# Earlier fetch and split of the next stage's first weight tile at the end of each feed-forward stage

A Trainium2 kernel in raw Bass, reviewed for correctness before it was run.

## The reference

~~~python
import jax, jax.numpy as jnp
from jax import lax
import numpy as np
D_MODEL = 1024
BATCH = 1
SEQ = 256
DEPTH = 2
N_A_LAYERS = DEPTH // 2
N_B_LAYERS = DEPTH - N_A_LAYERS
POOL_WINDOWS = (2, 4, 8, 16)
N_POOL_GROUPS = len(POOL_WINDOWS)
POOL_GROUP = D_MODEL // N_POOL_GROUPS
N_HEADS = 16
QK_NOPE_DIM = 128
QK_ROPE_DIM = 64
QK_DIM = QK_NOPE_DIM + QK_ROPE_DIM
V_DIM = 128
Q_LORA_RANK = 256
KV_LORA_RANK = 128
ROPE_THETA = 10000.0
Q_BLOCK = 128
D_FF = 2816
RMS_EPS = 1e-6
def rmsnorm(x, g):
    xf = x.astype(jnp.float32)
    y = xf * lax.rsqrt(jnp.mean(xf * xf, axis=-1, keepdims=True) + RMS_EPS)
    return (y * g.astype(jnp.float32)).astype(x.dtype)
def swiglu(u, wg, wu, wd):
    return (jax.nn.silu(u @ wg) * (u @ wu)) @ wd
def rope_tables(seq):
    pos = jnp.arange(seq, dtype=jnp.float32)
    inv_freq = ROPE_THETA ** (-jnp.arange(0, QK_ROPE_DIM, 2, dtype=jnp.float32) / QK_ROPE_DIM)
    ang = pos[:, None] * inv_freq[None, :]
    return jnp.cos(ang), jnp.sin(ang)
def apply_rope(x, cos, sin):
    half = x.shape[-1] // 2
    x1, x2 = x[..., :half], x[..., half:]
    c, s = cos.astype(x.dtype), sin.astype(x.dtype)
    return jnp.concatenate([x1 * c - x2 * s, x1 * s + x2 * c], axis=-1)
def pool_mixer(u, w_groups, scale):
    B, S, D = u.shape
    uf = u.astype(jnp.float32)
    c = jnp.cumsum(uf, axis=1)
    count = jnp.arange(1, S + 1, dtype=jnp.float32)[None, :, None]
    outs = []
    for g, w in enumerate(POOL_WINDOWS):
        sl = slice(g * POOL_GROUP, (g + 1) * POOL_GROUP)
        cg = c[..., sl]
        lag = jnp.pad(cg, ((0, 0), (w, 0), (0, 0)))[:, :S]
        mean = (cg - lag) / jnp.minimum(count, float(w))
        outs.append(mean - uf[..., sl])
    y = jnp.stack(outs, axis=2).astype(u.dtype)
    z = jnp.einsum('bsgc,gcd->bsgd', y, w_groups).reshape(B, S, D)
    return z * scale
def mla_shared_kv(h, kv_in_norm, w_dkv, ckv_norm, w_uk, w_uv, cos, sin):
    u = rmsnorm(h, kv_in_norm)
    kv_a = u @ w_dkv
    c_kv = rmsnorm(kv_a[..., :KV_LORA_RANK], ckv_norm)
    k_rope = apply_rope(kv_a[..., KV_LORA_RANK:], cos[None], sin[None])
    k_nope = jnp.einsum('bsr,rhd->bshd', c_kv, w_uk)
    v = jnp.einsum('bsr,rhd->bshd', c_kv, w_uv)
    return k_nope, k_rope, v
def mla_attention(u, q_lora_norm, w_dq, w_uq, w_o, k_nope, k_rope, v, cos, sin):
    B, S, _ = u.shape
    cq = rmsnorm(u @ w_dq, q_lora_norm)
    q = jnp.einsum('bsr,rhd->bshd', cq, w_uq)
    q_nope = q[..., :QK_NOPE_DIM]
    q_rope = apply_rope(q[..., QK_NOPE_DIM:], cos[None, :, None], sin[None, :, None])
    nblk = S // Q_BLOCK
    qn = q_nope.reshape(B, nblk, Q_BLOCK, N_HEADS, QK_NOPE_DIM).transpose(1, 0, 2, 3, 4)
    qr = q_rope.reshape(B, nblk, Q_BLOCK, N_HEADS, QK_ROPE_DIM).transpose(1, 0, 2, 3, 4)
    scale = QK_DIM ** -0.5
    key_pos = jnp.arange(S)
    def block(args):
        i, qn_b, qr_b = args
        s = (jnp.einsum('bqhd,bkhd->bhqk', qn_b, k_nope)
             + jnp.einsum('bqhr,bkr->bhqk', qr_b, k_rope))
        s = s.astype(jnp.float32) * scale
        q_pos = i * Q_BLOCK + jnp.arange(Q_BLOCK)
        mask = key_pos[None, :] <= q_pos[:, None]
        s = jnp.where(mask[None, None], s, -jnp.inf)
        p = jax.nn.softmax(s, axis=-1).astype(v.dtype)
        return jnp.einsum('bhqk,bkhd->bqhd', p, v)
    o = lax.map(block, (jnp.arange(nblk), qn, qr))
    o = o.transpose(1, 0, 2, 3, 4).reshape(B, S, N_HEADS * V_DIM)
    return o @ w_o
def first_inputs(seed: int = 0) -> dict:
    key = jax.random.key(seed)
    ks = jax.random.split(key, 32)
    f32 = jnp.float32
    def w(k, shape, fan_in):
        return jax.random.normal(k, shape, f32) * (fan_in ** -0.5)
    def gain(k, shape):
        return 1.0 + 0.02 * jax.random.normal(k, shape, f32)
    D, F, G, Dg = D_MODEL, D_FF, N_POOL_GROUPS, POOL_GROUP
    return {
        "x": jax.random.normal(ks[0], (BATCH, SEQ, D), f32),
        "ffn_pre_norm": gain(ks[1], (DEPTH, D)),
        "ffn_pre_wg": w(ks[2], (DEPTH, D, F), D),
        "ffn_pre_wu": w(ks[3], (DEPTH, D, F), D),
        "ffn_pre_wd": w(ks[4], (DEPTH, F, D), F),
        "mix_norm": gain(ks[5], (DEPTH, D)),
        "ffn_post_norm": gain(ks[6], (DEPTH, D)),
        "ffn_post_wg": w(ks[7], (DEPTH, D, F), D),
        "ffn_post_wu": w(ks[8], (DEPTH, D, F), D),
        "ffn_post_wd": w(ks[9], (DEPTH, F, D), F),
        "pool_w": w(ks[10], (N_A_LAYERS, G, Dg, Dg), Dg),
        "pool_scale": gain(ks[11], (N_A_LAYERS, D)),
        "kv_in_norm": gain(ks[12], (D,)),
        "w_dkv": w(ks[13], (D, KV_LORA_RANK + QK_ROPE_DIM), D),
        "ckv_norm": gain(ks[14], (KV_LORA_RANK,)),
        "w_uk": w(ks[15], (KV_LORA_RANK, N_HEADS, QK_NOPE_DIM), KV_LORA_RANK),
        "w_uv": w(ks[16], (KV_LORA_RANK, N_HEADS, V_DIM), KV_LORA_RANK),
        "q_lora_norm": gain(ks[17], (N_B_LAYERS, Q_LORA_RANK)),
        "w_dq": w(ks[18], (N_B_LAYERS, D, Q_LORA_RANK), D),
        "w_uq": w(ks[19], (N_B_LAYERS, Q_LORA_RANK, N_HEADS, QK_DIM), Q_LORA_RANK),
        "w_o": w(ks[20], (N_B_LAYERS, N_HEADS * V_DIM, D), N_HEADS * V_DIM),
        "final_norm": gain(ks[21], (D,)),
    }
def first_block(x, ffn_pre_norm, ffn_pre_wg, ffn_pre_wu, ffn_pre_wd, mix_norm,
              ffn_post_norm, ffn_post_wg, ffn_post_wu, ffn_post_wd,
              pool_w, pool_scale, kv_in_norm, w_dkv, ckv_norm, w_uk, w_uv,
              q_lora_norm, w_dq, w_uq, w_o, final_norm):
    S = x.shape[1]
    cos, sin = rope_tables(S)
    h = x
    k_nope = k_rope = v = None
    for l in range(DEPTH):
        h = h + 0.5 * swiglu(rmsnorm(h, ffn_pre_norm[l]), ffn_pre_wg[l], ffn_pre_wu[l], ffn_pre_wd[l])
        u = rmsnorm(h, mix_norm[l])
        if l < N_A_LAYERS:
            h = h + pool_mixer(u, pool_w[l], pool_scale[l])
        else:
            j = l - N_A_LAYERS
            h = h + mla_attention(u, q_lora_norm[j], w_dq[j], w_uq[j], w_o[j],
                                  k_nope, k_rope, v, cos, sin)
        h = h + 0.5 * swiglu(rmsnorm(h, ffn_post_norm[l]), ffn_post_wg[l], ffn_post_wu[l], ffn_post_wd[l])
        if l == N_A_LAYERS - 1:
            k_nope, k_rope, v = mla_shared_kv(h, kv_in_norm, w_dkv, ckv_norm, w_uk, w_uv, cos, sin)
    return rmsnorm(h, final_norm)
N_EVEN = (DEPTH + 1) // 2
N_ODD = DEPTH // 2
N_NORMS = 6
D_FF_2 = ((8 * D_MODEL // 3 + 127) // 128) * 128
FFN_RES = 0.5
SB_HEADS = 8
SB_HEAD_DIM = 64
SB_WIDTH = SB_HEADS * SB_HEAD_DIM
SB_BLOCK = 128
CONV_CH = D_MODEL // 2
CONV_WIDTH = 31
EVEN_IN = 3 * SB_WIDTH + 2 * CONV_CH
EVEN_OUT = SB_WIDTH + CONV_CH
GLA_HEADS = 4
GLA_KEY = D_MODEL // 2
GLA_VAL = D_MODEL
GLA_DK = GLA_KEY // GLA_HEADS
GLA_DV = GLA_VAL // GLA_HEADS
GATE_RANK = 16
GATE_TAU = 16.0
GLA_CHUNK = 64
ODD_IN = 2 * GLA_KEY + 2 * GLA_VAL + GATE_RANK
NORM_EPS = 1e-6
def rms_norm(x, g):
    xf = x.astype(jnp.float32)
    y = xf * lax.rsqrt(jnp.mean(xf * xf, axis=-1, keepdims=True) + NORM_EPS)
    return (y * g.astype(jnp.float32)).astype(x.dtype)
def layer_norm(x, g, b):
    xf = x.astype(jnp.float32)
    mu = jnp.mean(xf, axis=-1, keepdims=True)
    var = jnp.mean(jnp.square(xf - mu), axis=-1, keepdims=True)
    y = (xf - mu) * lax.rsqrt(var + NORM_EPS)
    return (y * g.astype(jnp.float32) + b.astype(jnp.float32)).astype(x.dtype)
def swiglu_2(x, w_in, w_out):
    a, b = jnp.split(x @ w_in, 2, axis=-1)
    return (jax.nn.silu(a) * b) @ w_out
def split_heads(t, n):
    B, S, W = t.shape
    return t.reshape(B, S, n, W // n).transpose(0, 2, 1, 3)
def merge_heads(t):
    B, H, S, d = t.shape
    return t.transpose(0, 2, 1, 3).reshape(B, S, H * d)
def stick_breaking_attention(q, k, v):
    B, H, S, Dh = q.shape
    scale = Dh ** -0.5
    outs = []
    for i in range(S // SB_BLOCK):
        t0, t1 = i * SB_BLOCK, (i + 1) * SB_BLOCK
        qb = q[:, :, t0:t1]
        kb = k[:, :, :t1]
        vb = v[:, :, :t1]
        z = jnp.einsum('bhqd,bhkd->bhqk', qb, kb).astype(jnp.float32) * scale
        mask = jnp.arange(t1)[None, :] < jnp.arange(t0, t1)[:, None]
        log_1m = jnp.where(mask, jax.nn.log_sigmoid(-z), 0.0)
        rest = lax.cumsum(log_1m, axis=3, reverse=True) - log_1m
        w = jnp.where(mask, jnp.exp(jax.nn.log_sigmoid(z) + rest), 0.0)
        outs.append(jnp.einsum('bhqk,bhkd->bhqd', w.astype(vb.dtype), vb))
    return jnp.concatenate(outs, axis=2)
def causal_depthwise_conv(x, w, b):
    K, C = w.shape
    xp = jnp.pad(x, ((0, 0), (K - 1, 0), (0, 0)))
    y = lax.conv_general_dilated(
        xp, w[:, None, :].astype(x.dtype), window_strides=(1,), padding='VALID',
        dimension_numbers=('NWC', 'WIO', 'NWC'), feature_group_count=C)
    return y + b.astype(x.dtype)
def even_mixer(h, w_in, w_out, dw_w, dw_b, ln_g, ln_b):
    proj = h @ w_in
    q, k, v, u, gate = jnp.split(
        proj, [SB_WIDTH, 2 * SB_WIDTH, 3 * SB_WIDTH, 3 * SB_WIDTH + CONV_CH], axis=-1)
    a_out = merge_heads(stick_breaking_attention(
        split_heads(q, SB_HEADS), split_heads(k, SB_HEADS), split_heads(v, SB_HEADS)))
    c = u * jax.nn.sigmoid(gate)
    c = causal_depthwise_conv(c, dw_w, dw_b)
    c = jax.nn.silu(layer_norm(c, ln_g, ln_b))
    return jnp.concatenate([a_out.astype(h.dtype), c], axis=-1) @ w_out
def gla_chunked(q, k, v, g):
    B, H, S, dk = q.shape
    dv = v.shape[-1]
    N = S // GLA_CHUNK
    def to_chunks(t):
        return t.reshape(B, H, N, GLA_CHUNK, t.shape[-1]).transpose(2, 0, 1, 3, 4)
    mask = jnp.tril(jnp.ones((GLA_CHUNK, GLA_CHUNK), dtype=bool))
    def step(state, inp):
        qc, kc, vc, gc = inp
        b = jnp.cumsum(gc, axis=2)
        inter = jnp.einsum('bhtk,bhkv->bhtv', qc * jnp.exp(b), state)
        diff = b[:, :, :, None, :] - b[:, :, None, :, :]
        decay = jnp.exp(jnp.where(mask[:, :, None], diff, -jnp.inf))
        scores = jnp.einsum('bhtk,bhsk,bhtsk->bhts', qc, kc, decay)
        out = inter + jnp.einsum('bhts,bhsv->bhtv', scores, vc)
        b_last = b[:, :, -1, :]
        state = jnp.exp(b_last)[..., None] * state + jnp.einsum(
            'bhsk,bhsv->bhkv', kc * jnp.exp(b_last[:, :, None, :] - b), vc)
        return state, out
    init = jnp.zeros((B, H, dk, dv), jnp.float32)
    _, o = lax.scan(step, init, (to_chunks(q), to_chunks(k), to_chunks(v), to_chunks(g)))
    return o.transpose(1, 2, 0, 3, 4).reshape(B, H, S, dv)
def odd_mixer(h, w_in, w_gate, b_gate, norm_g, w_out):
    proj = h @ w_in
    q, k, v, r, g_lr = jnp.split(
        proj, [GLA_KEY, 2 * GLA_KEY, 2 * GLA_KEY + GLA_VAL, 2 * GLA_KEY + 2 * GLA_VAL], axis=-1)
    g = jax.nn.log_sigmoid((g_lr @ w_gate + b_gate).astype(jnp.float32)) / GATE_TAU
    f32 = jnp.float32
    qh = split_heads(q, GLA_HEADS).astype(f32) * (GLA_DK ** -0.5)
    kh = split_heads(k, GLA_HEADS).astype(f32)
    vh = split_heads(v, GLA_HEADS).astype(f32)
    gh = split_heads(g, GLA_HEADS)
    o = gla_chunked(qh, kh, vh, gh)
    o = merge_heads(rms_norm(o, norm_g)).astype(h.dtype)
    return (o * jax.nn.silu(r)) @ w_out
def second_inputs(seed: int = 0) -> dict:
    key = jax.random.key(seed)
    ks = jax.random.split(key, 20)
    f32 = jnp.float32
    def w(k, shape, fan_in):
        return jax.random.normal(k, shape, f32) * (fan_in ** -0.5)
    return {
        "x": jax.random.normal(ks[0], (BATCH, SEQ, D_MODEL), f32),
        "norm_g": 1.0 + 0.05 * jax.random.normal(ks[1], (DEPTH, N_NORMS, D_MODEL), f32),
        "ffn1_w_in": w(ks[2], (DEPTH, D_MODEL, 2 * D_FF_2), D_MODEL),
        "ffn1_w_out": w(ks[3], (DEPTH, D_FF_2, D_MODEL), D_FF_2),
        "ffn2_w_in": w(ks[4], (DEPTH, D_MODEL, 2 * D_FF_2), D_MODEL),
        "ffn2_w_out": w(ks[5], (DEPTH, D_FF_2, D_MODEL), D_FF_2),
        "hyb_w_in": w(ks[6], (N_EVEN, D_MODEL, EVEN_IN), D_MODEL),
        "hyb_w_out": w(ks[7], (N_EVEN, EVEN_OUT, D_MODEL), EVEN_OUT),
        "conv_dw_w": w(ks[8], (N_EVEN, CONV_WIDTH, CONV_CH), CONV_WIDTH),
        "conv_dw_b": 0.02 * jax.random.normal(ks[9], (N_EVEN, CONV_CH), f32),
        "conv_ln_g": 1.0 + 0.05 * jax.random.normal(ks[10], (N_EVEN, CONV_CH), f32),
        "conv_ln_b": 0.02 * jax.random.normal(ks[11], (N_EVEN, CONV_CH), f32),
        "gla_w_in": w(ks[12], (N_ODD, D_MODEL, ODD_IN), D_MODEL),
        "gla_w_gate": w(ks[13], (N_ODD, GATE_RANK, GLA_KEY), GATE_RANK),
        "gla_b_gate": 0.02 * jax.random.normal(ks[14], (N_ODD, GLA_KEY), f32),
        "gla_norm_g": 1.0 + 0.05 * jax.random.normal(ks[15], (N_ODD, GLA_DV), f32),
        "gla_w_out": w(ks[16], (N_ODD, GLA_VAL, D_MODEL), GLA_VAL),
    }
def second_block(x, norm_g, ffn1_w_in, ffn1_w_out, ffn2_w_in, ffn2_w_out,
              hyb_w_in, hyb_w_out, conv_dw_w, conv_dw_b, conv_ln_g, conv_ln_b,
              gla_w_in, gla_w_gate, gla_b_gate, gla_norm_g, gla_w_out):
    h = x
    for l in range(DEPTH):
        g = norm_g[l]
        f = swiglu_2(rms_norm(h, g[0]), ffn1_w_in[l], ffn1_w_out[l])
        h = h + FFN_RES * rms_norm(f, g[1])
        hn = rms_norm(h, g[2])
        if l % 2 == 0:
            e = l // 2
            m = even_mixer(hn, hyb_w_in[e], hyb_w_out[e], conv_dw_w[e], conv_dw_b[e],
                           conv_ln_g[e], conv_ln_b[e])
        else:
            o = l // 2
            m = odd_mixer(hn, gla_w_in[o], gla_w_gate[o], gla_b_gate[o], gla_norm_g[o],
                          gla_w_out[o])
        h = h + rms_norm(m, g[3])
        f = swiglu_2(rms_norm(h, g[4]), ffn2_w_in[l], ffn2_w_out[l])
        h = h + FFN_RES * rms_norm(f, g[5])
    return h
def setup_inputs(seed=0):
    out = dict(first_inputs(seed))
    for name, value in second_inputs(seed + 1).items():
        if name != "x":
            out[name + "_2"] = value
    return out
def reference(
    x, ffn_pre_norm, ffn_pre_wg, ffn_pre_wu, ffn_pre_wd, mix_norm, ffn_post_norm, ffn_post_wg,
    ffn_post_wu, ffn_post_wd, pool_w, pool_scale, kv_in_norm, w_dkv, ckv_norm, w_uk, w_uv,
    q_lora_norm, w_dq, w_uq, w_o, final_norm, norm_g_2, ffn1_w_in_2, ffn1_w_out_2, ffn2_w_in_2,
    ffn2_w_out_2, hyb_w_in_2, hyb_w_out_2, conv_dw_w_2, conv_dw_b_2, conv_ln_g_2, conv_ln_b_2,
    gla_w_in_2, gla_w_gate_2, gla_b_gate_2, gla_norm_g_2, gla_w_out_2,
):
    x = first_block(
        x, ffn_pre_norm, ffn_pre_wg, ffn_pre_wu, ffn_pre_wd, mix_norm, ffn_post_norm,
        ffn_post_wg, ffn_post_wu, ffn_post_wd, pool_w, pool_scale, kv_in_norm, w_dkv, ckv_norm,
        w_uk, w_uv, q_lora_norm, w_dq, w_uq, w_o, final_norm,
    )
    return second_block(
        x, norm_g_2, ffn1_w_in_2, ffn1_w_out_2, ffn2_w_in_2, ffn2_w_out_2, hyb_w_in_2,
        hyb_w_out_2, conv_dw_w_2, conv_dw_b_2, conv_ln_g_2, conv_ln_b_2, gla_w_in_2,
        gla_w_gate_2, gla_b_gate_2, gla_norm_g_2, gla_w_out_2,
    )
_drawn_inputs = setup_inputs
def setup_inputs(seed=0):
    import zlib
    import numpy as np
    out = dict(_drawn_inputs(seed))
    spreads = {}
    factors = {'ffn_pre_norm': 2.786,
     'ffn_post_norm': 3.488,
     'kv_in_norm': 7.073,
     'ckv_norm': 7.119,
     'q_lora_norm': 8.0,
     'conv_ln_b_2': 3.471,
     'gla_b_gate_2': 8.0}
    for name, (base, spread) in spreads.items():
        noise = np.random.default_rng([zlib.crc32(name.encode()), seed]).standard_normal(out[name].shape)
        drawn = base * np.exp(spread * noise) if base else spread * noise
        out[name] = __import__('jax').numpy.asarray(drawn.astype(out[name].dtype))
    for name, factor in factors.items():
        out[name] = (out[name] * factor).astype(out[name].dtype)
    return out
~~~

## The kernel before

This version passed the check below.

Parts that the change does not touch are left out, as marked.

~~~python
import concourse.bass as bass
from concourse import mybir
from contextlib import ExitStack
P = 128
TOKENS, D, F = 256, 1024, 2816
TT = TOKENS // P
KD = D // P
NF = F // P
HEADS, ROPE, NOPE = 16, 64, 128
GROUP = 4
SB_PAIRS = 4
CONV_W, CONV_TILES = 31, 4
PE_TAPS = (0, 3, 3, 3)
POOL_REACH = P + 16
PAIRS = 9
ROWS_LEFT = NF - 2 * PAIRS
GLA_HEADS, GLA_DV = 4, 256
LEVELS = 7
EPS = 1e-6
QK_SCALE = float(NOPE + ROPE) ** -0.5
STAGES = (("ffn", 0), ("pool", 0), ("ffn", 1), ("kv", 0), ("ffn", 2), ("mla", 0), ("ffn", 3), ("final", 0),
          ("ffn", 4), ("hyb", 0), ("ffn", 5), ("ffn", 6), ("gla", 0), ("ffn", 7))
A_TILES = {"ffn": NF, "pool": 1, "kv": 2, "mla": 13, "final": 0, "hyb": 14, "gla": 16}
B_TILES = {"ffn": NF, "mla": 4, "gla": 1}
PRE_GAINS = ("ffn0", "pool", "ffn1", "kv", "ffn2", "mla", "ffn3", "ffn4", "hyb", "ffn5", "ffn6", "gla", "ffn7")
COL = {name: KD * i for i, name in enumerate(PRE_GAINS)}
# ... lines 27 to 31 left out
NCOL = _at
SCALED = ("kv", "hyb")
ROW_USERS = ("pool", "final", "ffn4", "hyb", "ffn5", "ffn6", "gla", "ffn7")
def stage_plan(stages):
    plan, at = [], dict(a=0, b=0, update=0, norm=0, square=0, xt=0, ffn=0, row=0, y=0, scaled=0, deferred=0, turned=0,
                        halves=0)
    for kind, i in stages:
        name = kind + str(i) if kind == "ffn" else kind
        second = kind in ("hyb", "gla") or (kind == "ffn" and i >= 4)
        reuse = bool(plan) and plan[-1]["kind"] == "kv"
        late = kind == "ffn" and not reuse
        raw = late or kind in ("mla", "gla")
        mixers = [p["kind"] for p in plan if p["kind"] != "final"]
        ahead = bool(mixers) and mixers[-1] == "ffn"
        before = plan[-1] if plan else None
        crossed = bool(before) and before["second"] and raw
        early = raw and bool(before) and not crossed and before["kind"] in ("ffn", "mla")
        opened = late and bool(plan)
        halved = opened and not second and not ahead
        s = dict(at, kind=kind, i=i, name=name, second=second, reuse=reuse, late=late, raw=raw, ahead=ahead,
# ... lines 52 to 55 left out
        if kind == "mla":
            s["norm"] = plan[0]["norm"]
        s["norm_mid"] = at["norm"] + rooted
        s["gates"] = NF * at["deferred"] + at["ffn"] - at["deferred"]
        s["norm_post"] = s["norm_mid"] + mid
        s["square_mid"] = at["square"] + pre * (1 if late else 2)
        s["square_post"] = s["square_mid"] + (0 if kind == "kv" else mid)
        plan.append(s)
        at["a"] += A_TILES[kind]
        at["b"] += B_TILES.get(kind, 0)
        at["norm"] += rooted + mid + (2 if second else 0)
        at["square"] = s["square_post"] + (4 if second else 0)
        at["xt"] += kind != "final" and not reuse
        at["turned"] += kind != "final" and not reuse
        at["ffn"] += kind == "ffn"
        at["row"] += name in ROW_USERS
        at["update"] += kind != "kv"
        at["y"] += kind not in ("kv", "final")
        at["scaled"] += 0 if kind == "final" or reuse or raw else 3 if kind in SCALED else 2
        at["deferred"] += late
        at["halves"] += halved or kind == "gla"
    return plan, at
def build(nc, wa, wb, x, cols_in, rows_in, ident_in, trig_in, pool_in, penal_in, sb_in, gla_in, gate_in, taps_in,
          out, stages=STAGES):
    f32, f32r = mybir.dt.float32, mybir.dt.float32r
    ALU, ACT, AX = mybir.AluOpType, mybir.ActivationFunctionType, mybir.AxisListType
    plan, total = stage_plan(stages)
    NA, NB, NORMS = total["a"], total["b"], total["norm"] + 2
    kinds = [s["kind"] for s in plan]
    ctx = ExitStack()
    with ctx:
        def sb(name, shape, dt=f32):
            return ctx.enter_context(nc.sbuf_tensor(name, shape, dt))
        def sem(name):
            return ctx.enter_context(nc.semaphore(name))
# ... lines 91 to 129 left out
        X = ctx.enter_context(nc.psum_tensor("X", [P, 4, 512], f32))
        Y = ctx.enter_context(nc.psum_tensor("Y", [P, 4, 512], f32))
# ... lines 132 to 282 left out
        GLA_ORDER = ((0, 0), (1, 0), (0, 1), (1, 1), (2, 0), (2, 1), (3, 0), (3, 1))
# ... lines 284 to 325 left out
            w = COL["conv_w"] + CONV_W * c + j
            return s_pad[:, c, j:j + TOKENS], cols[:, w:w + 1]
        block = ctx.enter_context(nc.Block())
        def oh(i):
            return xh[:, i, :] if i < 8 else oh2[:, i - 8, :]
        def ol(i):
            return xl[:, i, :] if i < 8 else ol2[:, i - 8, :]
        def loads(n, p):
            return 8 * (n - p) + 16
        def bank_view(tile, *dims):
            names = "abcd"[:len(dims)]
            spec = "p (" + " ".join(names) + ") -> p " + " ".join(names)
            return tile[:, :].rearrange(spec, **dict(zip(names, dims)))
        def wait_y(engine, s, t, half=1):
            engine.wait_ge(y_part, 4 * s["y"] + 2 * t + half + 1)
        def wait_h(engine, s, t, half=1):
            if s["update"] == 0:
                engine.wait_ge(x_loaded[t], 16)
            else:
                place = 2 * half + t if s["crossed"] else 2 * t + half
                engine.wait_ge(h_done, 4 * (s["update"] - 1) + place + 1)
        def wait_h_all(engine, s):
            engine.wait_ge(h_done, 4 * s["update"])
        HALF = [slice(0, 512), slice(512, 1024)]
        HEAD_AFTER = (0, 3, 5, 7)
        @block.sync
        def _(sp):
            def load_A(n, p, first=False):
                if not first:
                    sp.wait_ge(a_lo, n - 1)
                sp.dma_start(rawA[p][:, :], wa[n]).then_inc(a_loaded[p], 16)
            def load_B(n, p, first=False):
                if not first:
                    sp.wait_ge(b_lo, n - 1)
                sp.dma_start(rawB[p], wb[n]).then_inc(b_loaded[p], 16)
            sp.dma_start(ident[:, :], ident_in).then_inc(ident_loaded, 16)
            sp.dma_start(cols[:, 0:KD], cols_in[:, 0:KD]).then_inc(gain_loaded, 16)
            for t in range(TT):
                sp.dma_start(h[:, t, :], x[t]).then_inc(x_loaded[t], 16)
            sp.dma_start(rawA[0][:, 0:512], wa[0][:, 0:512]).then_inc(head_loaded[0], 16)
            sp.dma_start(rawA[0][:, 512:D], wa[0][:, 512:D]).then_inc(head_loaded[1], 16)
            sp.dma_start(rawA[0][:, D:2 * D], wa[0][:, D:2 * D]).then_inc(a_loaded[0], 16)
            for s in plan:
                a, b = s["a"], s["b"]
                if s["kind"] == "ffn":
                    pairs = PAIRS * s["ffn"]
                    if a:
                        load_A(a, a % 2)
                    load_A(a + 1, (a + 1) % 2, first=not a)
                    load_B(b, b % 2, first=not a)
                    if not a:
                        sp.dma_start(cols[:, KD:NCOL], cols_in[:, KD:NCOL]).then_inc(const_loaded, 16)
                    load_B(b + 1, (b + 1) % 2, first=not a)
                    load_A(a + 2, a % 2)
                    def pair_loads(j):
                        load_A(a + 1 + 2 * j, (a + 1) % 2)
                        load_A(a + 2 + 2 * j, a % 2)
                        sp.wait_ge(w_sum_done, pairs + j)
                        sp.wait_ge(b_lo, b + 2 * j)
                        for p in range(2):
                            sp.dma_start(rawB[(b + p) % 2], wb[b + p + 2 * j]).then_inc(b_loaded[(b + p) % 2], 16)
                    for j in range(1, PAIRS + 1):
                        pair_loads(j)
                    load_A(a + NF - 1, (a + NF - 1) % 2)
                    load_B(b + NF - 2, b % 2)
                    load_B(b + NF - 1, (b + 1) % 2)
                elif s["kind"] == "mla":
                    load_A(a, a % 2)
                    for g in range(4):
                        load_A(a + 1 + g, (a + 1 + g) % 2)
                        load_B(b + g, (b + g) % 2)
                    for n in range(a + 5, a + 13):
                        load_A(n, n % 2)
                elif s["kind"] == "gla":
                    for n in range(a, a + 16):
                        load_A(n, n % 2)
                        if n == a:
                            load_B(b, b % 2)
                else:
                    for n in range(a, a + A_TILES[s["kind"]]):
                        load_A(n, n % 2)
            sp.wait_ge(h_done, 4 * (total["update"] - 1) + 2)
            sp.dma_start(out[0], h[:, 0, :]).then_inc(out_done, 16)
            for half in range(2):
                sp.wait_ge(h_done, 4 * (total["update"] - 1) + 3 + half)
                sp.dma_start(out[1][:, HALF[half]], h[:, 1, HALF[half]]).then_inc(out_done, 16)
            sp.wait_ge(out_done, 48)
        @block.gpsimd
        def _(pool):
            nc.gpsimd.memset(minus_half[:, :], -0.5).then_inc(half_set, 1)
            nc.gpsimd.memset(flag[:, 0:1], 0.0).then_inc(a_free, 2)
            nc.gpsimd.memset(flag[:, 1:2], 0.0).then_inc(b_free, 2)
            pool.wait_ge(half_set, 1)
            def load_row(r):
                user = [s for s in plan if s["name"] == ROW_USERS[r]]
                if not user:
                    return
                if r >= 2:
                    before = [s for s in plan if s["name"] == ROW_USERS[r - 2]][0]
                    pool.wait_ge(h_done, 4 * before["update"] + 4)
                pool.dma_start(row_gain[r % 2][:, :], rows_in[r:r + 1, :].partition_broadcast(P)
                               ).then_inc(row_loaded[r % 2], 16)
            pending, eps_taken, sums_taken = [], [0], [0]
            for s in plan:
                def power(n):
                    nc.gpsimd.tensor_tensor(rstd[:, n:n + 1], ms_eps[:, n:n + 1], minus_half[:, :],
                                            ALU.pow).then_inc(rstd_done, 1)
                def powers(lo, hi):
                    for n in range(lo, hi):
                        eps_taken[0] += 1
                        pool.wait_ge(eps_done, eps_taken[0])
                        power(n)
                def sum_power(n, square, eps=EPS):
                    sums_taken[0] += 1
                    pool.wait_ge(ms_done, square)
                    nc.gpsimd.tensor_scalar(ms_eps[:, n:n + 1], ms[:, n, 0:1], ms[:, n, 1:2], eps, ALU.add, ALU.add
                                            ).then_inc(sum_eps, 1)
                    pool.wait_ge(sum_eps, sums_taken[0])
                    power(n)
                before_mixer = {"ffn1": ("mla",), "final": ("hyb",), "ffn5": ("gla",)}.get(s["name"], ())
                if s["late"]:
                    n = s["norm"]
# ... lines 448 to 451 left out
                    else:
                        pool.wait_ge(rstd_done, n + 2)
                        nc.gpsimd.tensor_scalar(half_root[:, :], rstd[:, n:n + 2], 0.5, None, ALU.mult
                                                ).then_inc(token_factor, 1)
                elif not s["reuse"] and s["kind"] != "mla":
                    sum_power(s["norm"], s["square"] + 2)
                    if s["kind"] == "pool" or s["raw"]:
                        sum_power(s["norm"] + 1, s["square"] + 4)
                    else:
# ... lines 461 to 489 left out
                if s["kind"] == "kv":
                    n = s["norm_mid"]
                    pool.wait_ge(kv_eps, 1)
                    nc.gpsimd.tensor_tensor(rstd[:, n:n + TT], ms_eps[:, n:n + TT],
                                            minus_half.broadcast_to([P, TT]), ALU.pow).then_inc(rstd_done, TT)
                elif s["kind"] == "hyb":
                    n = s["norm_mid"]
                    pool.wait_ge(ln_eps, 1)
                    nc.gpsimd.tensor_tensor(rstd[:, n:n + TT], ms_eps[:, n:n + TT],
                                            minus_half.broadcast_to([P, TT]), ALU.pow).then_inc(rstd_done, TT)
                elif s["kind"] == "gla":
                    n = s["norm"]
                    pool.wait_ge(rstd_done, n + TT)
# ... lines 503 to 531 left out
        def _(act):
# ... lines 533 to 537 left out
            def split_A(n, p, part=None):
                if isinstance(n, int) and n >= NA:
                    return
                if part != 1 or isinstance(n, int) and n == 0:
                    act.wait_ge(a_loaded[p], loads(n, p))
                    act.wait_ge(a_free, n + 1)
                    if isinstance(n, int) and plan[1]["kind"] == "pool" and n == plan[1]["a"]:
                        act.wait_ge(pool_weighted, 1)
                cut = slice(0, 2 * D) if part is None else slice(D * part, D * part + D)
# ... lines 547 to 577 left out
            def xt_hi(s, gain, ks=range(KD)):
                pooled = s["kind"] == "pool"
                slot = pool_slot if pooled else x_slot
                for k in ks:
                    act.wait_ge(xt_psum, KD * s["turned"] + (k + 1 if k < 4 or pooled else KD))
                    if k >= 6 and not pooled:
                        act.wait_ge(xl_done, KD * s["xt"] + k - 1)
# ... lines 585 to 603 left out
            def ffn(s):
                a, b, e = s["a"], s["b"], NF * s["ffn"]
                taken = (NF - 1) * s["ffn"]
                warm(ACT.Silu)
                if a == 0:
# ... lines 609 to 613 left out
                if s["halved"]:
                    wait_h(act, s, 0)
                    token_square(0)
                elif s["reuse"]:
                    split_A(a + 1, (a + 1) % 2, 0).then_inc(lead_hi, 1)
                    split_A(a + 1, (a + 1) % 2, 1)
                elif a and not s["ahead"]:
                    split_A(a + 1, (a + 1) % 2)
                if not s["reuse"]:
# ... lines 623 to 626 left out
                if s["halved"]:
                    split_A(a + 1, (a + 1) % 2, 0).then_inc(half_hi, 1)
                    token_square(1)
                    split_A(a + 1, (a + 1) % 2, 1)
                elif s["late"]:
                    token_square(0)
                    token_square(1)
# ... lines 634 to 666 left out
                def evict(f, p):
                    bank = X[:, 2, :] if isinstance(f, int) and f == 1 else X[:, 3, :]
                    act.wait_ge(up_psum, e + 1 + f)
                    if not isinstance(f, int) or f > 1:
                        act.wait_ge(prod_done, e + f - 1)
                    nc.scalar.activation(act_sh[:, :, p, :], bank.rearrange("p (a b) -> p a b", b=TOKENS), ACT.Copy
                                         ).then_inc(evicted, 1)
                def silu(f, p):
                    if s["late"]:
                        act.wait_ge(gate_scaled, s["gates"] + 1 + f)
                    elif not isinstance(f, int) or f:
                        act.wait_ge(evicted, taken + f)
                    if s["late"] or not isinstance(f, int) or f:
                        nc.scalar.activation(act_s[:, p, :], act_s[:, p, :], ACT.Silu).then_inc(silu_done, 1)
                    else:
# ... lines 682 to 701 left out
                    silu(0, 0)
                evict(1, 1)
                silu(1, 1)
                split_A(a + 3, (a + 1) % 2)
                product_parts(0)
                evict(2, 0)
                sum_parts(0)
                split_A(a + 4, a % 2)
                silu(2, 0)
                raw_parts(1)
                evict(3, 1)
                silu(3, 1)
                split_A(a + 5, (a + 1) % 2)
                with act.Fori(2, PAIRS) as j:
                    product_parts(j - 1)
                    sum_parts(j - 1)
                    evict(2 * j, 0)
                    split_A(a + 2 * j + 2, a % 2)
                    silu(2 * j, 0)
                    raw_parts(j)
                    evict(2 * j + 1, 1)
                    silu(2 * j + 1, 1)
                    split_A(a + 2 * j + 3, (a + 1) % 2)
                f = 2 * PAIRS
                product_parts(PAIRS - 1)
                sum_parts(PAIRS - 1)
                evict(f, 0)
                split_A(a + f + 2, a % 2)
                silu(f, 0)
                left_weights(0)
                left_product(0)
                act.wait_ge(w_sum_lo, pairs + PAIRS)
                joint_copy(X[:, 0, :], 0)
                evict(f + 1, 1)
                silu(f + 1, 1)
                split_A(a + f + 3, (a + 1) % 2)
                act.wait_ge(all_sums_psum, pairs + PAIRS)
                joint_copy(Y[:, 3, :], 1536)
                left_product(1)
                left_weights(1)
                left_weights(2)
                evict(f + 2, 0)
                silu(f + 2, 0)
                left_product(2)
                left_weights(3)
                evict(f + 3, 1)
                silu(f + 3, 1)
                left_product(3)
                split_A(a + f + 4, a % 2)
                split_A(a + f + 5, (a + 1) % 2)
                if a == 0:
                    act.wait_ge(const_loaded, 16)
                if s["second"]:
                    norm_out(s)
            def pooling(s):
                norm_in(s)
                xt_hi(s, "pool")
            def latent(s):
                norm_in(s)
                xt_hi(s, "kv", range(6))
                second_hi(s, "ffn2", range(4))
                xt_hi(s, "kv", (6, 7))
                split_A(s["a"] + 2, (s["a"] + 2) % 2, 0).then_inc(lead_hi, 1)
                split_A(s["a"] + 2, (s["a"] + 2) % 2, 1)
                second_hi(s, "ffn2", range(4, KD))
            def latent_square():
                act.wait_ge(kv_psum, 1)
                nc.scalar.activation(kv_sq, Y[:, 2, 0:TOKENS], ACT.Square, scale=P ** -0.5).then_inc(kv_squared, 1)
            def latent_root():
                act.wait_ge(kv_root, 1)
                nc.scalar.activation(kv_r, Y[:, 1, 0:TOKENS], ACT.Copy).then_inc(kv_root_out, 1)
            def latent_hi():
                act.wait_ge(ckv_normed, 1)
                nc.scalar.activation(ckvh[:, :], kv_n, ACT.Copy).then_inc(ckv_hi, 1)
            def mla(s):
                a, b = s["a"], s["b"]
                raw_squares(s, 0)
                warm(ACT.Exp)
                xt_hi(s, "mla")
                split_B(b, b % 2)
                raw_squares(s, 1)
                def values(g):
                    for t in range(TT):
                        act.wait_ge(mproj_psum, 8 * g + 1 + t)
                        nc.scalar.activation(m_v[:, g % 2, t, :], X[:, t, :], ACT.Copy
                                             ).then_inc(mproj_free[t], 1)
                for t in range(TT):
                    act.wait_ge(cq_psum, t + 1)
                    mean_square(s["norm_mid"] + t, Y[:, 2 + t, 0:2 * P], m_p[:, t, 0:2 * P], (2 * P) ** -0.5)
                values(0)
                split_B(b + 1, (b + 1) % 2)
# ... lines 793 to 1059 left out
            warm(ACT.Copy)
            for s in plan:
                if s["kind"] == "final":
                    norm_in(s)
                else:
                    {"ffn": ffn, "pool": pooling, "kv": latent, "mla": mla, "hyb": hyb, "gla": gla}[s["kind"]](s)
        @block.vector
        def _(dve):
# ... lines 1068 to 1082 left out
            def split_A(n, p):
                if isinstance(n, int) and n >= NA:
                    return
                dve.wait_ge(a_hi, n + 1)
# ... lines 1087 to 1103 left out
            def norm_in(s, dst=None, src=None):
                for t in range(TT):
# ... lines 1106 to 1109 left out
                    if t and s["kind"] in SCALED:
# ... lines 1111 to 1113 left out
                        continue
                    nc.vector.tensor_scalar((dst or diag)(t), src(t) if src else ident[:, :], rstd[:, n:n + 1],
                                            None, ALU.mult).then_inc(diag_done, 1)
            def xt_lo(s, gain, ks=range(KD)):
# ... lines 1118 to 1126 left out
            def second_lo(gain, ks):
                for k in ks:
                    dve.wait_ge(oh_done, k + 1)
                    nc.vector.scalar_tensor_tensor(ol2[:, k, :], x_slot(k),
                                                   cols[:, COL[gain] + k:COL[gain] + k + 1],
                                                   oh2[:, k, :].bitcast(f32), ALU.mult, ALU.subtract
                                                   ).then_inc(ol_done, 1)
            def weigh_pooling(n):
                gain = row_gain[0].rearrange("p (g r c) -> p g r c", g=4, r=1).broadcast_to([P, 4, 2, 256])
                raw = rawA[n % 2].rearrange("p (g r c) -> p g r c", g=4, r=2)
# ... lines 1137 to 1151 left out
            def update(s, factor):
# ... lines 1153 to 1158 left out
                chain0 = chain[0]
                crossed = s is not plan[-1] and plan[plan.index(s) + 1]["crossed"]
                def weighted(t, half):
                    cut = HALF[half]
# ... lines 1163 to 1182 left out
            def ffn(s):
                a, b, e = s["a"], s["b"], NF * s["ffn"]
                taken = (NF - 1) * s["ffn"]
                if s["reuse"]:
                    latent_turned()
                    dve.wait_ge(lead_hi, 2)
                    half_A(a + 1, 0, lead_lo)
                    latent_eps(plan[plan.index(s) - 1])
                    dve.wait_ge(a_hi, a + 2)
                    half_A(a + 1, 1, a_lo)
# ... lines 1193 to 1197 left out
                if s["halved"]:
# ... lines 1199 to 1202 left out
                    half_A(a + 1, 1, a_lo)
                elif a == 0:
                    dve.wait_ge(head_hi, 4)
                    nc.vector.tensor_tensor(loA[1][:, 0:D], rawA[1][:, 0:D], hiA[1][:, 0:D].bitcast(f32), ALU.subtract
                                            ).then_inc(head_lo, 1)
                    dve.wait_ge(a_hi, 2)
                    nc.vector.tensor_tensor(loA[1][:, D:2 * D], rawA[1][:, D:2 * D],
                                            hiA[1][:, D:2 * D].bitcast(f32), ALU.subtract).then_inc(a_lo, 1)
                elif not s["reuse"]:
                    split_A(a + 1, (a + 1) % 2)
                if s["late"] and not s["halved"]:
# ... lines 1214 to 1258 left out
                def product_sums(j):
                    dve.wait_ge(prod_done, NF * s["ffn"] + 2 * j + 2)
                    blocks = prod.rearrange("p (a b) -> p a b", b=P)
                    nc.vector.tensor_tensor(blocks[:, 4:6, :], blocks[:, 7:8, :].broadcast_to([P, 2, P]),
# ... lines 1263 to 1333 left out
                    outer_sums(j)
                    product(2 * j, 0)
                    split_A(a + 2 * j + 2, a % 2)
                    raw_low(j)
                    rooted(2 * j + 1, 1)
                    third_sum(j)
                    product(2 * j + 1, 1)
                    product_sums(j)
                    fourth_sum(j)
                f = 2 * PAIRS
                joints = 5 * s["ffn"]
                product_low(PAIRS - 1)
                split_A(a + f + 1, (a + 1) % 2)
                sum_low(PAIRS - 1)
                rooted(f, 0)
                product(f, 0)
                split_A(a + f + 2, a % 2)
                left_weights_low(0)
                left_product_low(0)
                dve.wait_ge(joint_copied, 2 * s["ffn"] + 1)
                nc.vector.tensor_tensor(Y[:, 0, :], Y[:, 0, :], sums[:, 0:512], ALU.add).then_inc(bank_joined, 1)
                rooted(f + 1, 1)
                product(f + 1, 1)
                split_A(a + f + 3, (a + 1) % 2)
                dve.wait_ge(all_sums_psum, pairs + PAIRS)
                nc.vector.tensor_tensor(sums[:, 512:1024], X[:, 1, :], sums[:, 0:512], ALU.add).then_inc(joint_chain, 1)
                dve.wait_ge(joint_chain, 3 * s["ffn"] + 1)
                nc.vector.tensor_tensor(Y[:, 1, :], Y[:, 1, :], sums[:, 512:1024], ALU.subtract).then_inc(joint_chain, 1)
                nc.vector.tensor_tensor(sums[:, 1024:1536], sums[:, 512:1024], X[:, 2, :], ALU.subtract
                                        ).then_inc(joint_chain, 1)
                dve.wait_ge(joint_copied, 2 * s["ffn"] + 2)
                dve.wait_ge(joint_chain, 3 * s["ffn"] + 2)
                nc.vector.tensor_tensor(Y[:, 1, :], Y[:, 1, :], sums[:, 1536:2048], ALU.add).then_inc(bank_joined, 1)
                dve.wait_ge(joint_chain, 3 * s["ffn"] + 3)
                nc.vector.tensor_tensor(Y[:, 2, :], Y[:, 2, :], sums[:, 1024:1536], ALU.add).then_inc(bank_joined, 1)
                nc.vector.tensor_tensor(Y[:, 3, :], Y[:, 3, :], sums[:, 1024:1536], ALU.subtract).then_inc(bank_joined, 1)
                left_product_low(1)
                left_weights_low(1)
                rooted(f + 2, 0)
                product(f + 2, 0)
                left_weights_low(2)
                left_product_low(2)
                left_weights_low(3)
                rooted(f + 3, 1)
                product(f + 3, 1)
                left_product_low(3)
                if a == 0 and plan[1]["kind"] == "pool":
                    weigh_pooling(plan[1]["a"])
                split_A(a + f + 4, a % 2)
                update(s, 0.5)
            def pooling(s):
                dve.wait_ge(phase_loaded["pool"], 16)
                norm_in(s, pool_s, pool_m)
                n = s["a"] + 1
                dve.wait_ge(a_hi, n + 1)
                half_A(n, 0)
                xt_lo(s, "pool")
                half_A(n, 1, a_lo)
                update(s, 1.0)
            def final(s):
                gain = wait_row(s)
                for t in range(TT):
                    n = s["norm"] + t
                    if t:
                        add_eps(n, s["square"] + 2 * t + 2)
                    dve.wait_ge(rstd_done, n + 1)
                    for half in range(2):
                        cut = HALF[half]
                        nc.vector.scalar_tensor_tensor(h[:, t, cut], h[:, t, cut], rstd[:, n:n + 1], gain[:, cut],
                                                       ALU.mult, ALU.mult).then_inc(h_done, 1)
            def rotate(out_ap, straight, swapped, tmp, done):
                chain[0] += 2
                nc.vector.tensor_tensor(tmp[:, 0, :], straight, trig[:, 0, :], ALU.mult).then_inc(vec_chain, 1)
                nc.vector.tensor_tensor(tmp[:, 1, :], swapped, trig[:, 1, :], ALU.mult).then_inc(vec_chain, 1)
                dve.wait_ge(vec_chain, chain[0])
                nc.vector.tensor_tensor(out_ap, tmp[:, 0, :], tmp[:, 1, :], ALU.add).then_inc(done, 1)
            def latent(s):
                norm_in(s)
                xt_lo(s, "kv", range(4))
                split_A(s["a"] + 1, (s["a"] + 1) % 2)
                xt_lo(s, "kv", range(4, KD))
                second_lo("ffn2", range(4))
                dve.wait_ge(lead_hi, 1)
                half_A(s["a"] + 2, 0, lead_lo)
                second_lo("ffn2", range(4, KD))
                dve.wait_ge(a_hi, s["a"] + 3)
                half_A(s["a"] + 2, 1, a_lo)
            def latent_turned():
                dve.wait_ge(phase_loaded["mla"], 32)
                dve.wait_ge(kv_psum, 2)
                chain[0] += 2
# ... lines 1425 to 1445 left out
            def mla(s):
# ... lines 1447 to 1477 left out
                def projections(g):
                    if g == 1:
                        split_A(a + 3, (a + 3) % 2)
                    elif g:
                        ahead(g)
                    for p in range(2):
# ... lines 1484 to 1531 left out
            def hyb(s):
# ... lines 1533 to 1537 left out
                def conv(n, tiles):
                    for m in range(n):
# ... lines 1540 to 1544 left out
                        if PE_TAPS[c] and taken[c] == PE_TAPS[c]:
                            dve.wait_ge(taps_done, c)
                            ins = nc.vector.scalar_tensor_tensor(s_acc[:, c, :], src, w, s_acc[:, c, :],
                                                                 ALU.mult, ALU.add)
                        elif taken[c] == 0:
                            dve.wait_ge(sgated, c + 1)
                            ins = nc.vector.tensor_scalar(s_acc[:, c, :], src, w,
# ... lines 1552 to 1638 left out
            def gla(s):
# ... lines 1640 to 1741 left out
                update(s, 1.0)
            for s in plan:
                {"ffn": ffn, "pool": pooling, "kv": latent, "mla": mla, "final": final, "hyb": hyb,
                 "gla": gla}[s["kind"]](s)
        @block.tensor
        def _(pe):
# ... lines 1748 to 1768 left out
            def transposes(s, t, parts=(0, 1), fill=(0, 0)):
# ... lines 1770 to 1774 left out
                for part in parts:
# ... lines 1776 to 1780 left out
                    for k in (range(0, 3), range(3, KD))[part]:
                        dst, src = x_slot(k)[:, P * t:P * t + P], h[:, t, P * k:P * k + P]
                        if s["raw"]:
                            ins = nc.tensor.transpose(dst, src, ident[:, :])
                        elif copied:
                            ins = nc.tensor.transpose(dst, xs[:, t, P * k:P * k + P], ident[:, :])
                        else:
# ... lines 1788 to 1792 left out
            def first_transposes(s):
                before = plan[plan.index(s) - 1]["kind"]
                if s["kind"] == "hyb":
                    transposes(s, 0)
                    transposes(s, 1)
                    return
                if s["crossed"]:
# ... lines 1800 to 1802 left out
                    return
                if before == "final":
                    transposes(s, 0, (0, 1), (14, 2))
                elif before == "mla":
                    transposes(s, 0, (1,))
                elif not s["early"]:
                    transposes(s, 0, (0,))
                    transposes(s, 1, (0,))
                    transposes(s, 0, (1,))
                    return
                transposes(s, 1, (0,), (8, 0) if before == "final" else (0, 0))
            def following(s):
                n = plan.index(s) + 1
                if n < len(plan) and plan[n]["early"]:
                    transposes(plan[n], 0, (0,) if s["kind"] == "mla" else (0, 1))
            def opening(s, out_aps, done, one_bank=False):
                n = s["a"]
# ... lines 1820 to 1823 left out
                for k in range(KD):
                    for j in range(2):
                        if (k, j) == late and s["raw"]:
                            transposes(s, 1, (1,))
                        if j == 0:
                            pe.wait_ge(xh_done, KD * s["xt"] + k + 1)
                        mm(out_aps[j], wh[:, j, k, :], xh[:, k, :], start=k == 0 and (j == 0 or not one_bank), stop=False)
                        mm(out_aps[j], wl[:, j, k, :], xh[:, k, :], start=False, stop=False)
                for k in range(KD):
                    wait_x(s, k)
                    for j in range(2):
                        ins = mm(out_aps[j], wh[:, j, k, :], xl[:, k, :], start=False,
                                 stop=k == KD - 1 and (j == 1 or not one_bank))
                        if k == KD - 1 and done[j]:
                            ins.then_inc(done[j], 1)
# ... lines 1839 to 1852 left out
            def first_block(s, out_ap, other_ap, done, other_done, between=None):
                n = s["a"]
                for j, dst in enumerate((out_ap, other_ap)):
                    if s["reuse"] and j == 0:
                        pe.wait_ge(lead_lo, 1)
                    elif n:
                        wait_A(n)
                    wh, wl = bank_view(hiA[n % 2], 2, KD, P), bank_view(loA[n % 2], 2, KD, P)
                    for k in range(KD):
# ... lines 1862 to 1868 left out
                        ins = by_weights(dst, wh[:, j, k, :], wl[:, j, k, :], k, k == 0, k == KD - 1,
                                         tokens_h(s), tokens_l(s))
                    if j or done:
                        ins.then_inc(other_done if j else done, 1)
                    if j == 0 and between:
# ... lines 1874 to 1899 left out
            def ffn(s):
# ... lines 1901 to 1959 left out
                def gate_up(f, p, fresh=False):
# ... lines 1961 to 1966 left out
                    if not fresh:
                        pe.wait_ge(evicted, (NF - 1) * s["ffn"] + f - 1)
                    block_of(f, p, 0, (roots if s["late"] else latent_roots) if fresh else None)
                    if fresh:
# ... lines 1971 to 2044 left out
                left(1)
                pe.wait_ge(b_lo, b + NF - 1)
                pe.wait_ge(prod_lo, ROWS_LEFT * s["ffn"] + 3)
                for half in range(2):
                    down_half(2, 0, half)
                down_half(2, 1, 0)
                pe.wait_ge(b_lo, b + NF)
                pe.wait_ge(prod_lo, ROWS_LEFT * s["ffn"] + 4)
                for half in range(2):
# ... lines 2054 to 2664 left out
def kernel(**inputs):
# ... lines 2666 to 2671 left out
    args = [nc.dram_tensor(name, a.shape, mybir.dt.from_np(a.dtype), kind="ExternalInput").ap()
            for name, a in arrays.items()]
    out = nc.dram_tensor("out", (TT, P, D), mybir.dt.float32, kind="ExternalOutput").ap()
# ... lines 2675 to 2678 left out
~~~

## The change

The change hides the load of the next stage's first A tile behind the last blocks of a feed-forward stage. The sync queue issues `load_A(a + NF, a % 2)` ahead of the last B tile, and the following stage skips that load when its `fetched` flag says it was already made. ScalarE and VectorE split the tile into high and low parts among the leftover row blocks instead of after them. In the first stage the split stays at the end, but the pooling weights are scaled earlier.

~~~diff
--- before.py
+++ after.py
@@ -364,13 +364,14 @@
                 sp.dma_start(h[:, t, :], x[t]).then_inc(x_loaded[t], 16)
             sp.dma_start(rawA[0][:, 0:512], wa[0][:, 0:512]).then_inc(head_loaded[0], 16)
             sp.dma_start(rawA[0][:, 512:D], wa[0][:, 512:D]).then_inc(head_loaded[1], 16)
             sp.dma_start(rawA[0][:, D:2 * D], wa[0][:, D:2 * D]).then_inc(a_loaded[0], 16)
-            for s in plan:
+            for i, s in enumerate(plan):
                 a, b = s["a"], s["b"]
+                fetched = bool(i) and s["kind"] != "final" and plan[i - 1]["kind"] == "ffn"
                 if s["kind"] == "ffn":
                     pairs = PAIRS * s["ffn"]
-                    if a:
+                    if a and not fetched:
                         load_A(a, a % 2)
                     load_A(a + 1, (a + 1) % 2, first=not a)
                     load_B(b, b % 2, first=not a)
                     if not a:
@@ -387,23 +388,27 @@
                     for j in range(1, PAIRS + 1):
                         pair_loads(j)
                     load_A(a + NF - 1, (a + NF - 1) % 2)
                     load_B(b + NF - 2, b % 2)
+                    if a + NF < NA:
+                        load_A(a + NF, a % 2)
                     load_B(b + NF - 1, (b + 1) % 2)
                 elif s["kind"] == "mla":
-                    load_A(a, a % 2)
+                    if not fetched:
+                        load_A(a, a % 2)
                     for g in range(4):
                         load_A(a + 1 + g, (a + 1 + g) % 2)
                         load_B(b + g, (b + g) % 2)
                     for n in range(a + 5, a + 13):
                         load_A(n, n % 2)
                 elif s["kind"] == "gla":
                     for n in range(a, a + 16):
-                        load_A(n, n % 2)
+                        if n > a or not fetched:
+                            load_A(n, n % 2)
                         if n == a:
                             load_B(b, b % 2)
                 else:
-                    for n in range(a, a + A_TILES[s["kind"]]):
+                    for n in range(a + fetched, a + A_TILES[s["kind"]]):
                         load_A(n, n % 2)
             sp.wait_ge(h_done, 4 * (total["update"] - 1) + 2)
             sp.dma_start(out[0], h[:, 0, :]).then_inc(out_done, 16)
             for half in range(2):
@@ -740,15 +745,18 @@
                 left_product(1)
                 left_weights(1)
                 left_weights(2)
                 evict(f + 2, 0)
+                if a:
+                    split_A(a + f + 4, a % 2)
                 silu(f + 2, 0)
                 left_product(2)
                 left_weights(3)
                 evict(f + 3, 1)
                 silu(f + 3, 1)
                 left_product(3)
-                split_A(a + f + 4, a % 2)
+                if not a:
+                    split_A(a + f + 4, a % 2)
                 split_A(a + f + 5, (a + 1) % 2)
                 if a == 0:
                     act.wait_ge(const_loaded, 16)
                 if s["second"]:
@@ -1372,15 +1380,18 @@
                 rooted(f + 2, 0)
                 product(f + 2, 0)
                 left_weights_low(2)
                 left_product_low(2)
+                if a:
+                    split_A(a + f + 4, a % 2)
+                elif plan[1]["kind"] == "pool":
+                    weigh_pooling(plan[1]["a"])
                 left_weights_low(3)
                 rooted(f + 3, 1)
                 product(f + 3, 1)
                 left_product_low(3)
-                if a == 0 and plan[1]["kind"] == "pool":
-                    weigh_pooling(plan[1]["a"])
-                split_A(a + f + 4, a % 2)
+                if not a:
+                    split_A(a + f + 4, a % 2)
                 update(s, 0.5)
             def pooling(s):
                 dve.wait_ge(phase_loaded["pool"], 16)
                 norm_in(s, pool_s, pool_m)
~~~

## The check

The check is the build for the chip, then a run in the instruction-level simulator with its race detector on. The run must end, and the outputs must be finite and agree with the reference within bounds. The ways it can end:

A. it passes
B. a data race: two accesses to the same memory (SBUF, PSUM or DRAM) that nothing orders, a PSUM bank conflict among them
C. a semaphore race: a wait that different increments can meet, or an increment or clear that is not ordered with a wait and can change what the wait sees
D. deadlock or hang: instructions wait on each other for ever, whether the build finds the cycle, the simulator stops, or the run times out
E. NaN or inf turns up in an output or on the way
F. wrong values: finite, but they differ from the reference by more than the check allows
G. a read of memory that was never written or still holds another tile's data, or an access out of bounds
H. the build refuses the kernel: no space, an operand or instruction that the hardware rules do not allow, or a check of the builder such as low-precision accumulation
I. the chip stops the program with an error

## The review, before the run

**Load counts, stage by stage.** Each tile must be loaded exactly once, because ScalarE waits for `a_loaded[p]` to reach `loads(n, p) = 8 * (n - p) + 16`. That is one increment of 16 per tile of that parity.

The first A tiles of the stages are:
- ffn0 0, pool 22, ffn1 23, kv 45, ffn2 47, mla 69, ffn3 82
- final 104 (no tiles), ffn4 104, hyb 126, ffn5 140, ffn6 162, gla 184, ffn7 200; `NA` is 222

The producer side is `if a + NF < NA: load_A(a + NF, a % 2)`, run by every ffn except ffn7. The consumer side is `fetched = bool(i) and s["kind"] != "final" and plan[i - 1]["kind"] == "ffn"`.
- pool, kv, mla, hyb, ffn6 and gla directly follow an ffn. They skip one load each, so they match.
- ffn3 fetches tile 104. The next plan entry is `final`, which owns no A tiles. ffn4 comes after it with `plan[i - 1]["kind"] == "final"`, so `fetched` is False and `if a and not fetched: load_A(a, a % 2)` loads tile 104 again.

`final` really is a plan entry: `plan.append(s)` is unconditional, and `first_transposes` tests `before == "final"`.

**What the second load does.** Its only guard is `sp.wait_ge(a_lo, n - 1)`, that is 103, which the first load of tile 104 already met. It is issued right behind ffn3's `load_B(b + NF - 1, ...)`, once `left_weights_low(1)` has finished.

Nothing on the sync queue waits for the first copy. Two DMAs therefore write all of `rawA[0]` with no order between them; the Trainium skill's DMA page says that sharing a queue does not order them.

ScalarE's `split_A(a + f + 4, a % 2)` waits for `a_loaded[0] >= 848`, which the first copy satisfies. It then reads `rawA[0]` while the second copy may still be writing. VectorE's low split reads the same bytes. The data are identical, but the accesses are unordered.

**Semaphore consequence.** The second copy lifts `a_loaded[0]` to 864, which is the threshold for tile 106. From there every even tile's wait is met one load early, so later splits can read the previous tile or a half-written one. Two transfers in flight on one semaphore also let mixed increments meet 848. The overlapping write comes no later than its own increment, so a data race is the likelier first report.

**Checked and found safe**
- Sync order: `load_A(a + 22)` needs `a_lo >= a + 21`, given by `split_A(a + f + 2)`. VectorE runs that before `left_weights_low(0)`, which the preceding `load_B` already needs. No new cycle.
- `hiA` reuse: the earlier ScalarE split needs `a_free >= a + 23`, meaning PE is done with tile a + 20. It follows `evict(f + 2, 0)`, which waits for that block's `up_psum`.
- VectorE's earlier split waits for `a_hi`. ScalarE raises it before `silu(f + 2, 0)` and `left_product(2)`, which VectorE's preceding steps already need. No deadlock.
- Increment order of `a_hi` and `a_lo`: tile a + 21 is still split before a + 22 on both engines.
- First stage: `weigh_pooling` waits on tile 22, now loaded ahead of B tile 21. ScalarE still splits it last, behind `pool_weighted`.
- Last stage: 222 < 222 is false, and the splits return for `n >= NA`.
- Shapes, dtypes, PSUM banks and arithmetic are unchanged.

**Least trusted place:** the `fetched` test at ffn4, which looks one plan entry back across the tileless `final`.

A 3%, B 68%, C 21%, D 3%, E 1%, F 2%, G 1%, H 1%, I 0%

Forecast: B

## The result

The version failed with a data race.

~~~text
RaceCondition: Single-core race (core 0)
WRITE(rawA0) without proper synchronization with prior op READ(rawA0) which is Activation instruction #650, but this WRITE is only synchronized with Activation instructions through #647. The current op is SDMA packets on HWDGE queue of SP (qSPDynamicHW) engines 0,1,2,3,4,5,6,7,8,9,10,11,12,13,14,15 (#204 on engine 0).
Prior Instruction I-2208 : ACT Activation wait:S[a_free]>=105 out=[dt.float32r@hiA0_set:[[2048, 128], [1, 2048]]] in=[dt.float32@rawA0_set:[[2048, 128], [1, 2048]], 0, 1, 0] func=ActivationFunctionType.Copy  update:S[a_hi]++1
Current Instruction I-450 :  SP DMACopy wait:S[a_lo]>=103 out=[dt.float32@rawA0_set:[[2048, 128], [1, 2048]]] in=[dt.float32@in_wa_set+27262976:[[2048, 128], [1, 2048]]] queue=qSPDynamicHW mode=Copy oob_is_err=True cce_op=AluOpType.bypass single_packet=False ant_dge_precooked=True  update:S[a_loaded0]+=16
~~~

## The repair

A later version passed the same check. Against the failing version:

~~~diff
--- before.py
+++ after.py
@@ -359,21 +359,23 @@
                     sp.wait_ge(b_lo, n - 1)
                 sp.dma_start(rawB[p], wb[n]).then_inc(b_loaded[p], 16)
             sp.dma_start(ident[:, :], ident_in).then_inc(ident_loaded, 16)
             sp.dma_start(cols[:, 0:KD], cols_in[:, 0:KD]).then_inc(gain_loaded, 16)
             for t in range(TT):
                 sp.dma_start(h[:, t, :], x[t]).then_inc(x_loaded[t], 16)
             sp.dma_start(rawA[0][:, 0:512], wa[0][:, 0:512]).then_inc(head_loaded[0], 16)
             sp.dma_start(rawA[0][:, 512:D], wa[0][:, 512:D]).then_inc(head_loaded[1], 16)
             sp.dma_start(rawA[0][:, D:2 * D], wa[0][:, D:2 * D]).then_inc(a_loaded[0], 16)
-            for i, s in enumerate(plan):
+            fetched = False
+            for s in plan:
+                if s["kind"] == "final":
+                    continue
                 a, b = s["a"], s["b"]
-                fetched = bool(i) and s["kind"] != "final" and plan[i - 1]["kind"] == "ffn"
                 if s["kind"] == "ffn":
                     pairs = PAIRS * s["ffn"]
                     if a and not fetched:
                         load_A(a, a % 2)
                     load_A(a + 1, (a + 1) % 2, first=not a)
                     load_B(b, b % 2, first=not a)
                     if not a:
                         sp.dma_start(cols[:, KD:NCOL], cols_in[:, KD:NCOL]).then_inc(const_loaded, 16)
                     load_B(b + 1, (b + 1) % 2, first=not a)
@@ -403,18 +405,19 @@
                 elif s["kind"] == "gla":
                     for n in range(a, a + 16):
                         if n > a or not fetched:
                             load_A(n, n % 2)
                         if n == a:
                             load_B(b, b % 2)
                 else:
                     for n in range(a + fetched, a + A_TILES[s["kind"]]):
                         load_A(n, n % 2)
+                fetched = s["kind"] == "ffn"
             sp.wait_ge(h_done, 4 * (total["update"] - 1) + 2)
             sp.dma_start(out[0], h[:, 0, :]).then_inc(out_done, 16)
             for half in range(2):
                 sp.wait_ge(h_done, 4 * (total["update"] - 1) + 3 + half)
                 sp.dma_start(out[1][:, HALF[half]], h[:, 1, HALF[half]]).then_inc(out_done, 16)
             sp.wait_ge(out_done, 48)
         @block.gpsimd
         def _(pool):
             nc.gpsimd.memset(minus_half[:, :], -0.5).then_inc(half_set, 1)
~~~

## Which parts matter

Each of these was run through the same check:

- only the part of the repair at lines 368 to 370 (from `for i, s in enumerate(plan):`) of the failing version: failed with a data race ("RaceCondition: Single-core race (core 0) / WRITE(rawA0) without proper synchronization with prior op WRITE(rawA0) that updates a_loaded0 to 192, but this WRITE only waited on a_loaded0 >= 176. Both are SDMA packets (numbered per (queue, engine) ring, over the whole run, in the order their producers registered them): prior is packets on HWDGE queue of SP (qSPDynamicHW) engines 0,1,2,3,4,5,6,7,8,9,10,11,12,13,14,15 (#50 on engine 0); current is packets on HWDGE queue of SP (qSPDynamicHW) engines 0,1,2,3,4,5,6,7,8,9,10,11,12,13,14,15 (#52 on engine 0): same")
- only the part of the repair at lines 412 to 412 (from `sp.wait_ge(h_done, 4 * (total["update"] - 1) + 2)`) of the failing version: failed with a data race, as before

## Why

**The fault.** Two loads of A tile 104 are issued. The new line in the feed-forward branch, `if a + NF < NA:` / `load_A(a + NF, a % 2)`, runs in ffn3 (a = 82) and fetches tile 82 + 22 = 104. The next plan entry is `final`, which owns no A tiles, so ffn4 also starts at a = 104.

At ffn4 the flag is `plan[i - 1]["kind"] == "ffn"`. The entry before it is `final`, so `fetched` is False, and `if a and not fetched:` loads tile 104 a second time.

**The message, number by number.**
- The write's source offset is 27262976 elements. A tile is 128 × 2048 = 262144 elements, and 104 × 262144 = 27262976, so it is tile 104.
- Its wait `S[a_lo]>=103` is `sp.wait_ge(a_lo, n - 1)` with n = 104.
- The prior read waits for `S[a_free]>=105`, which is `act.wait_ge(a_free, n + 1)` with n = 104. It is ScalarE's `split_A(a + f + 4, a % 2)` in ffn3, 82 + 18 + 4 = 104.

So the duplicate overwrites `rawA[0]` while nothing orders it after the split that reads the first copy. A wait on `a_lo` of 103 covers tile 102, the buffer's previous tenant, but not tile 104.

On the sync queue the duplicate also stands behind `load_B(b + NF - 1, (b + 1) % 2)`, which waits for `left_weights_low(1)`. After `left_weights(1)`, ScalarE runs `left_weights(2)`, `evict(f + 2, 0)` and then the split. If each call is one instruction, this fits "only synchronized with Activation instructions through #647" against a read at #650. The body of `left_weights` is not printed, so that mapping is an inference.

**The repair.** `fetched = s["kind"] == "ffn"` at the end of a trip, together with `continue` for `final`, makes the flag remember the last stage that owns tiles. After ffn3 it stays True across `final`, and ffn4 skips its load. `final` loaded nothing before, so skipping it loses nothing. Every tile is again loaded once, so this is a cure and also restores the `a_loaded` counts.

**What the partial runs decide.** Both places are needed.
- With only the loop head changed, `fetched` stays False for ever and the pool stage loads tile 22 again. The message agrees: the first copy raises `a_loaded0` to 192 = 8 × 22 + 16, while the second load is ordered only after 176, the count for tile 20.
- With only the closing assignment, the old line at the head overwrites the flag on each trip, and the failure is as before.

The dropped `enumerate` is tidying, since `i` is no longer used. The moved splits and the earlier `weigh_pooling` are untouched by the repair and pass with it.

**Not settled.** In the failing version the two copies of tile 104 also lack an order. Why the checker named the read rather than the first write is not shown. Whether a semaphore error or wrong values would have followed was not run.

## On a chip

It can go wrong there, though no chip run or timing is shown. The duplicate carries the same bytes, so the overwrite itself may do no harm, but it lifts `a_loaded[0]` to 864, the threshold for tile 106, so that split can start before its tile has landed and use stale or half-written weights. This rests on the code's `loads(n, p)` counts and on the Trainium skill's DMA page, which says that only the full 16 of a transfer's increment, not an intermediate value, means that all its data has landed.

## The review in hindsight

The review was right in letter and cause. What decided it was listing each stage's first A tile and matching every fetch against every skip. That gave "ffn4 comes after it with `plan[i - 1]["kind"] == "final"`, so `fetched` is False".

It then checked the remaining guard, 103, and found that the first load already meets it. It also placed the second load after `left_weights_low(1)`.

It led with the two DMAs writing over each other. The tool reported the other pair it named, ScalarE's split against the second copy, with the read first and the write after it. The review described that pair as a read "while the second copy may still be writing" and called the accesses unordered; the tool states the other order, a later write that nothing holds back until the read is done. This is a small difference of emphasis.

Its list of safe points on the moved splits is consistent with the repaired version, which keeps those moves and passes.

## What to carry to other kernels

When a load moves from its consumer's stage into the stage before, pair every early fetch with exactly one skipped load over the whole plan, including stages that own no tiles. A test of the previous list entry is not a test of the previous stage that uses the resource. A guard computed from the tile number, such as `sp.wait_ge(a_lo, n - 1)`, covers the buffer's previous tenant and not the first copy of the same tile, so it does not hold a duplicate back from racing with readers of that copy. A duplicate also shifts a counting semaphore, so later waits with thresholds computed from tile numbers are met early.
